# A change to a kernel

A Trainium2 kernel in raw Bass. Each change is traced through the code before it is run; then its result is given, and at the end why.

## The inputs

From the reference program:

~~~python
D_MODEL = 1024
BATCH = 1
SEQ = 256
DEPTH = 2
CHUNK = 64
N_META = 16
A_HEADS = 8
A_HEAD_DIM = 64
A_WIDTH = A_HEADS * A_HEAD_DIM
W_LORA = 64
A_LORA = 64
G_LORA = 128
A_IN = 3 * A_WIDTH + W_LORA + A_LORA + G_LORA
A_SPLITS = [A_WIDTH, 2 * A_WIDTH, 3 * A_WIDTH, 3 * A_WIDTH + W_LORA, 3 * A_WIDTH + W_LORA + A_LORA]
LNX_EPS = 64e-5
B_WIDTH = 512
CONV_WIDTH = 31
C_WIDTH = 512
POOL_WINDOWS = (2, 4, 8, 16)
C_GROUPS = len(POOL_WINDOWS)
C_GROUP_DIM = C_WIDTH // C_GROUPS
N_BRANCH = 3
IN_WIDTH = A_IN + 2 * B_WIDTH + C_WIDTH + N_BRANCH * D_MODEL
IN_SPLITS = [A_IN, A_IN + 2 * B_WIDTH, A_IN + 2 * B_WIDTH + C_WIDTH]
D_FF = 2816
N_EXPERTS = 8
TOP_K = 2
MOE_BLOCK = 256
N_DENSE = (DEPTH + 1) // 2
N_MOE = DEPTH // 2
RMS_EPS = 1e-6
LN_EPS = 1e-5
kernel_name = 'hybrid_stream_encoder_block'
~~~

The reference program's inputs, by name, type and shape:

~~~text
x: float32 [1, 256, 1024]
meta_tokens: float32 [16, 1024]
mix_norm_g: float32 [2, 1024]
w_in: float32 [2, 1024, 6400]
gate_b: float32 [2, 3072]
a_mu: float32 [2, 1792]
a_w0: float32 [2, 512]
a_w2: float32 [2, 64, 512]
a_a0: float32 [2, 512]
a_a2: float32 [2, 64, 512]
a_g2: float32 [2, 128, 512]
a_kk: float32 [2, 512]
a_ka: float32 [2, 512]
a_rk: float32 [2, 8, 64]
a_lnx_w: float32 [2, 512]
a_lnx_b: float32 [2, 512]
b_conv_w: float32 [2, 31, 1, 512]
b_conv_b: float32 [2, 512]
b_ln_g: float32 [2, 512]
b_ln_b: float32 [2, 512]
c_pool_w: float32 [2, 4, 128, 128]
c_scale: float32 [2, 512]
proj_a: float32 [2, 512, 1024]
proj_b: float32 [2, 512, 1024]
proj_c: float32 [2, 512, 1024]
w_out: float32 [2, 1024, 1024]
ffn_norm_g: float32 [2, 1024]
ffn_gate: float32 [1, 1024, 2816]
ffn_up: float32 [1, 1024, 2816]
ffn_down: float32 [1, 2816, 1024]
router_w: float32 [1, 1024, 8]
router_b: float32 [1, 8]
exp_gate: float32 [1, 8, 1024, 2816]
exp_up: float32 [1, 8, 1024, 2816]
exp_down: float32 [1, 8, 2816, 1024]
final_norm_g: float32 [1024]
~~~

## The kernel

This version passes the check below. Parts that the changes do not touch are left out, as marked.

~~~python
from contextlib import ExitStack
import numpy as np
import concourse.bass as bass
from concourse import mybir
F32 = mybir.dt.float32
F32R = mybir.dt.float32r
U8 = mybir.dt.uint8
I32 = mybir.dt.int32
ALU = mybir.AluOpType
ACT = mybir.ActivationFunctionType
AX_X = mybir.AxisListType.X
P = 128
D = 1024
KD = D // P
SEQ = 256
META = 16
T = META + SEQ
DEPTH = 2
HD = 64
NPAIR = 4
AW = NPAIR * P
A_TILES, C_TILES, B_TILES = 14, 4, 8
A_IN = A_TILES * P
TAPS = 31
PADC = 16
F = 2816
FT = F // P
E = 8
SLOTS = 128
PASSES = SEQ // SLOTS
FG = F // 256
SPLITS = 3
CHUNKS = [(0, META)] + [(META + i * HD, HD) for i in range(SEQ // HD)]
NCH = len(CHUNKS)
RMS_EPS, LN_EPS, LNX_EPS = 1e-6, 1e-5, 64e-5
DECAY = float(np.exp(-0.5))
COLS = dict(gate_b=(0, 24), w0=(24, 4), a0=(28, 4), mix_g=(32, 8), mu=(40, 14), kk=(54, 4), ka=(58, 4), rk=(62, 4),
            lnx_w=(66, 4), lnx_b=(70, 4), conv_b=(74, 4), b_g=(78, 4), b_b=(82, 4), c_scale=(86, 4), ffn_g=(90, 8))
NPAR = 98
CF = dict(ident=(0, 128), head_mean=(128, 128), d_mean=(256, 128), c_mean=(384, 128), strict64=(512, 128),
          incl64=(640, 64), strict16=(704, 32), incl16=(736, 16), inv_win=(752, 64), before=(816, 128),
          ones=(944, 128), slot=(1072, 128), eps=(1200, 3))
NCF = 1203
CU_SCAN = 0
CU_64 = T * NPAIR
CU_16 = CU_64 + 6 * 2 * 128
NCU = CU_16 + 4 * 2 * 32
ARENA = 30912
RING = 7
ERING = 22
EARLY = 8
UNIT = 1024
Z_ORDER = [12, 13, 4, 5, 6, 7, 0, 1, 2, 3, 8, 9, 10, 11] + [22, 23, 24, 25] + list(range(14, 22))
W_IN_UNITS = 26
MIX_UNITS = W_IN_UNITS + 3 * 4 * 3 + 8
FFN_UNITS = 11 * 4 + FT
MOE_UNIT0 = 2 * MIX_UNITS + FFN_UNITS
RAW = {l * (MIX_UNITS + FFN_UNITS) + W_IN_UNITS + 3 * i for l in range(DEPTH) for i in range(12)}
KIND_AT = [sum(w in RAW for w in range(u)) for u in range(MOE_UNIT0)]
E_SPLIT0 = MOE_UNIT0 - len(RAW)
def split_at(u):
    return u - KIND_AT[u]
def constants():
    f = np.zeros((P, NCF), np.float32)
    u = np.zeros((P, NCU), np.float32)
    def put(name, a):
        f[:a.shape[0], CF[name][0]:CF[name][0] + a.shape[1]] = a
# ... lines 68 to 84 left out
    put("inv_win", np.tile(np.concatenate([1.0 / np.minimum(np.arange(1, 17), 2 << j) for j in range(4)])[None], (P, 1)))
    put("before", i[:, None] < i[None])
    put("ones", np.ones((P, P)))
    put("slot", np.tile(i[None], (P, 1)))
    put("eps", np.tile(np.array([RMS_EPS, LN_EPS, LNX_EPS])[None], (P, 1)))
    starts = np.ones(T)
    starts[[o for o, _ in CHUNKS]] = 0
    u[:, CU_SCAN:CU_SCAN + NPAIR * T] = np.tile(starts, NPAIR)[None]
    return f, u
def build(nc, x, meta, w_in, lora, g2, pool_w, params, conv_w, proj_a, proj_b, proj_c, w_out,
          ffn_gate, ffn_up, ffn_down, router_w, router_b, exp_gate, exp_up, exp_down, final_g, const_f, const_u, out):
    ctx = ExitStack()
    with ctx:
        def sb(name, cols, dt=F32):
            return ctx.enter_context(nc.sbuf_tensor(name, [P, cols], dt))
        def sem(name):
            return ctx.enter_context(nc.semaphore(name))
        ps = ctx.enter_context(nc.psum_tensor("ps", [P, 8, 512], F32))
# ... lines 103 to 107 left out
        omka = sb("omka", NPAIR)
        taps = sb("taps", DEPTH * NPAIR * TAPS)
        lora_w = sb("lora_w", AW)
        g2_w = sb("g2_w", AW)
# ... lines 112 to 117 left out
        def take(n):
            v = arena[:, at[0]:at[0] + n]
            at[0] += n
            return v
# ... lines 122 to 139 left out
        glu = take(NPAIR * (T + TAPS - 1)).rearrange("p (j t) -> p j t", j=NPAIR)
        yB_flat = take(NPAIR * T)
        yB = yB_flat.rearrange("p (j t) -> p j t", j=NPAIR)
        yC = zc[:, :, PADC:]
        th2 = take(2 * T).rearrange("p (j t) -> p j t", j=2)
# ... lines 145 to 148 left out
        def cb(b, slot, w, rows, n=1):
            o = b * 4608 + slot * 512
            return region[0:rows, o:o + 4 * w].rearrange("p (j c) -> p j c", j=NPAIR)
# ... lines 152 to 189 left out
        def parts(o, n, buffers):
            return [[split[:, o + (2 * b + i) * n:o + (2 * b + i + 1) * n] for i in range(2)] for b in range(buffers)]
# ... lines 192 to 198 left out
        YBANK = {(0, 0): 0, (1, 0): 1, (0, 1): 2, (1, 1): 3}
        def c_(name, rows=P):
            return cf[0:rows, CF[name][0]:CF[name][0] + CF[name][1]]
        def p_(l, name, j=None):
            o, w = COLS[name]
            o += l * NPAR
            return par[:, o:o + w] if j is None else par[:, o + j:o + j + 1]
        def wide(ap, n):
            return ap.unsqueeze(2).broadcast_to([ap.shape[0], ap.shape[1], n])
        def block(buf, rows, j, o, n):
            return buf[0:rows, j * 2 * T + 2 * o:j * 2 * T + 2 * o + 2 * n]
        def halves(buf, part, h, o, n, chunks):
            v = buf[part, :].rearrange("p (j c) -> p j c", j=NPAIR)[:, :, 2 * o:2 * o + 2 * n * chunks]
            return v.rearrange("p j (c h n) -> p j c h n", h=2, n=n)[:, :, :, h]
        def cols(v, part, o, n, chunks):
            return v[part, :, o:o + n * chunks].rearrange("p j (c n) -> p j c n", n=n)
        ALLP, LOW, HIGH = slice(0, P), slice(0, HD), slice(HD, P)
        SPANS = [(0, META, 1), (META, HD, NCH - 1)]
# ... lines 217 to 236 left out
        lora_mixed, lora_act = sem("lora_mixed"), sem("lora_act")
        lora_ready, lora_taken = sem("lora_ready"), sem("lora_taken")
        gd_tanh, gd_done = sem("gd_tanh"), sem("gd_done")
        glu_done = sem("glu_done")
        kk_sq, kk_ss = sem("kk_sq"), sem("kk_ss")
        decay_log, decay_exp = sem("decay_log"), sem("decay_exp")
        bonus_in, bonus_ready = sem("bonus_in"), sem("bonus_ready")
        wkv_in = sem("wkv_in")
        pooled, pool_ready, pool_taken = sem("pooled"), sem("pool_ready"), sem("pool_taken")
        merge_ready, gate_done, merge_taken = sem("merge_ready"), sem("gate_done"), sem("merge_taken")
        out_ready = sem("out_ready")
        w_prod, w_dve, w_act = sem("w_prod"), sem("w_dve"), sem("w_act")
        x_init = sem("x_init")
        w_id = sem("w_id")
        conv_done = sem("conv_done")
        stat_ready = sem("stat_ready")
        stat_cen, stat_sq = sem("stat_cen"), sem("stat_sq")
        kk_floor = sem("kk_floor")
        root_done = sem("root_done")
        yb_lin, yb_tanh = sem("yb_lin"), sem("yb_tanh")
        yb_done, ya_done = sem("yb_done"), sem("ya_done")
        g_ready = sem("g_ready")
        hu_ready, hu_gate, hu_taken = sem("hu_ready"), sem("hu_gate"), sem("hu_taken")
        down_ready, down_taken = sem("down_ready"), sem("down_taken")
        tr_ready, tr_taken, res_taken = sem("tr_ready"), sem("tr_taken"), sem("res_taken")
        logit_ready, gap_ready, gap_exp = sem("logit_ready"), sem("gap_ready"), sem("gap_exp")
        sel_ready, pos_ready, route_done = sem("sel_ready"), sem("pos_ready"), sem("route_done")
        pick_ready, gather_ready, gather_taken = sem("pick_ready"), sem("gather_ready"), sem("gather_taken")
        moe_step = sem("moe_step")
        ering_in = [sem(f"ering_in{i}") for i in range(ERING)]
        w_hi = sem("w_hi")
# ... lines 268 to 274 left out
        CONST_DMAS = 4
        def c0_of(l):
            return 0 if l < DEPTH - 1 else META
        def levels(n):
            return 5 if n == HD else 3
        GROUPS = [[0, 1], [2, 3], [4]]
# ... lines 281 to 299 left out
        ORDER = wkv_schedule()
        prod_at = {key: i + 1 for i, key in enumerate(ORDER)}
        def taker(g):
            return "act" if g in ("TB", "TK", "TV", "TN", "R", "U", "Y") or g[0] == "W" else "dve"
# ... lines 304 to 307 left out
        def wkv_count(l, c, g):
            return l * len(ORDER) + prod_at[(c, g)]
        def taken(eng, l, c, g):
            if taker(g) == "act":
                eng.wait_ge(w_act, l * len(act_at) + act_at[(c, g)])
            else:
                eng.wait_ge(w_dve, l * len(dve_at) + dve_at[(c, g)])
        BANK = {"M1": 0, "M2": 1, "TB": 2, "TK": 3, "TV": 0, "TN": 1, "W": 2, "P": 3, "Q": 0, "R": 1, "U": 2, "Y": 3, "S": 0}
        def kind_of(g):
            return g[0] if g[0] in "WPQ" else g
        def before_in_bank(c, g):
            seq = [k for k in ORDER if k[0] % 2 == c % 2]
            for k in reversed(seq[:seq.index((c, g))]):
                if BANK[kind_of(k[1])] == BANK[kind_of(g)]:
                    return k
            return None
        def mr(b, which, rows):
            at_ = b * 4608 + S_MR * 512 + which * 256
            return region[0:rows, at_:at_ + 2 * rows].rearrange("p (j c) -> p j c", j=NPAIR)
        S_W, S_NT, S_X, S_XT, S_MAK, S_MR, S_V, S_B, S_K = range(9)
        blk = ctx.enter_context(nc.Block())
        @blk.sync
        def _(sp):
            def slot(u):
                return ring[:, (u % RING) * UNIT:(u % RING + 1) * UNIT]
            def unit(u, shape, src):
                if u >= RING:
                    before = u - RING
                    if before in RAW:
                        sp.wait_ge(raw_used, KIND_AT[before] + 1)
                    else:
                        sp.wait_ge(w_lo, split_at(before) + 1)
                dst = slot(u) if shape is None else slot(u).rearrange("p (k c) -> p k c", k=shape)
                sp.dma_start(dst, src).then_inc(ring_in[u % RING], 16)
            def columns(u, w, c):
                v = w.rearrange("(k p) c -> p k c", p=P)
                for h in range(2):
                    unit(u + h, 4, v[:, 4 * h:4 * h + 4, c:c + 256])
            def swiglu_units(u, wg, wu, wd):
                for g in range(FT // 2):
                    columns(u, wg, 256 * g)
                    columns(u + 2, wu, 256 * g)
                    u += 4
                for ft in range(FT):
                    unit(u, None, wd[ft * P:(ft + 1) * P, :])
                    u += 1
# ... lines 354 to 371 left out
            def expert_units(e, n):
                g_, u_, d_ = (w[bass.ds(e, 1)].rearrange("a r c -> (a r) c") for w in (wg, wu, wd))
                gv, uv = (w.rearrange("(k p) c -> p k c", p=P) for w in (g_, u_))
                for i in range(FFN_UNITS):
                    if not isinstance(n, int) or i >= ERING:
                        sp.wait_ge(e_split, i - ERING + 1 + n * FFN_UNITS)
                    elif i < EARLY:
                        sp.wait_ge(w_prod, DEPTH * len(ORDER))
                    elif i < EARLY + RING:
                        sp.wait_ge(w_lo, E_SPLIT0 - RING + (i - EARLY) + 1)
                    else:
# ... lines 383 to 385 left out
                    if i < 4 * FG:
                        g, r_ = divmod(i, 4)
                        v, h = ((gv, uv)[r_ // 2], r_ % 2)
                        sp.dma_start(dst.rearrange("p (k c) -> p k c", k=4), v[:, 4 * h:4 * h + 4, 256 * g:256 * g + 256]).then_inc(ering_in[i % ERING], 16)
# ... lines 390 to 396 left out
            with sp.register("passes") as passes:
                sp.reg_mov(passes, E)
                for q in range(1, PASSES):
                    with sp.Fori(0, E) as e:
                        count = sp.value_load(count_i[0:1, bass.ds(e, 1)].bitcast(I32))
                        with sp.If(count > q * SLOTS):
                            expert_units(e, sp.snap(passes))
                            sp.reg_add(passes, passes, 1)
# ... lines 405 to 409 left out
        def _(pool):
            pool.wait_ge(const_in, 16 * CONST_DMAS)
            pool.tensor_copy(cu[:, :], stage).then_inc(masks_done, 1)
            pool.wait_ge(masks_done, 1)
            pool.memset(za[:, :, 0:1], 0.0)
            pool.memset(zc[:, :, 0:PADC], 0.0)
            pool.memset(glu[:, :, 0:TAPS - 1], 0.0)
            for v in (bd_a, bd_b, bd_k, bd_v):
                pool.memset(v, 0.0)
            pool.memset(state, 0.0).then_inc(prep_done, 1)
            def small(l):
                pool.dma_start(lora_w[:, :], lora[l]).then_inc(small_in, 16)
                pool.dma_start(g2_w[:, :], g2[l]).then_inc(small_in, 16)
                pool.dma_start(pool_wt[:, :].rearrange("p (j d) -> p j d", j=NPAIR),
                               pool_w[l].rearrange("j c d -> c j d")).then_inc(small_in, 16)
            small(0)
            pool.dma_start(rout_w[:, :].rearrange("p (k e) -> p k e", e=E),
                           router_w[0].rearrange("(k p) e -> p k e", p=P)).then_inc(moe_in, 16)
            pool.dma_start(rout_b[:, :], router_b[0].partition_broadcast(P)).then_inc(moe_in, 16)
            def w_rest(first, last):
                for u in range(first, last):
                    if u in RAW:
                        continue
                    hi, lo = wsplit[split_at(u) % SPLITS]
                    pool.wait_ge(w_hi, split_at(u) + 1)
                    pool.tensor_tensor(lo, ring[:, (u % RING) * UNIT:(u % RING + 1) * UNIT], hi.bitcast(F32), ALU.subtract).then_inc(w_lo, 1)
            u = 0
            for l in range(DEPTH):
                if l > 0:
                    pool.wait_ge(h_ready, 2 * l + 1)
                    pool.memset(za[:, :, 0:1], 0.0)
                    pool.memset(zc[:, :, 0:PADC], 0.0)
                    pool.memset(glu[:, :, 0:TAPS - 1], 0.0)
                    for v in (bd_a, bd_b, bd_k, bd_v):
                        pool.memset(v, 0.0)
                    pool.memset(state, 0.0).then_inc(prep_done, 1)
                    small(l)
                w_rest(u, u + W_IN_UNITS)
                for grp in GROUPS:
                    for c in grp:
                        n = CHUNKS[c][1]
                        if c < 2:
                            pool.wait_ge(wkv_in, l + 1)
                        else:
                            pool.wait_ge(w_prod, wkv_count(l, c - 2, "S"))
                        eye = c_("ident", 2 * n)[:, 0:2 * n].unsqueeze(1).broadcast_to([2 * n, NPAIR, 2 * n])
                        pool.tensor_copy(cb(c % 2, 2, 2 * n, 2 * n), eye)
                        pool.tensor_copy(cb(c % 2, 3, 2 * n, 2 * n), eye).then_inc(w_id, 1)
                w_rest(u + W_IN_UNITS, u + MIX_UNITS)
                u += MIX_UNITS
                if l == 0:
                    w_rest(u, u + FFN_UNITS)
                    u += FFN_UNITS
            pool.wait_ge(h_ready, 2 * DEPTH)
            pool.dma_start(fg, final_g.partition_broadcast(P)).then_inc(moe_in, 16)
        @blk.tensor
        def _(pe):
# ... lines 467 to 469 left out
            def open_unit(u):
                if u in RAW:
                    pe.wait_ge(ring_in[u % RING], 16 * (u // RING + 1))
                else:
                    pe.wait_ge(w_lo, split_at(u) + 1)
                if u > 0:
                    release[0] = raw_used if u - 1 in RAW else split_used
                return ring[:, (u % RING) * UNIT:(u % RING + 1) * UNIT] if u in RAW else wsplit[split_at(u) % SPLITS]
            def mmu(*a, **k):
                ins = mm(*a, **k)
                if release[0] is not None:
                    ins.then_inc(release[0], 1)
                release[0] = None
                return ins
            def mm3(o, w, x, start, stop):
                mmu(o, w[0], x[0], start=start, stop=False)
                mm(o, w[0], x[1], start=False, stop=False)
                return mm(o, w[1], x[0], start=False, stop=stop)
            def tokens(c0):
                return lambda k: [v[:, k, c0:T] for v in xr]
            def column_pair(u, outs, rhs, ready=None):
                for h in range(2):
                    w = open_unit(u + h)
                    for i, o in enumerate(outs):
                        for k in range(4):
                            if ready is not None and i == 0:
                                ready(4 * h + k)
                            at_ = k * 256 + i * P
                            last = mm3(o, [v[:, at_:at_ + P] for v in w], rhs(4 * h + k),
                                       start=(h == 0 and k == 0), stop=(h == 1 and k == 3))
                        if h == 1:
                            yield i, last
            def ssq(m, c0):
                pe.wait_ge(sq_done, m + 1)
                for k in range(KD):
                    last = mm(ps[:, 7, 0:T - c0], c_("d_mean"), sq[:, k, c0:T], start=(k == 0), stop=(k == KD - 1))
                last.then_inc(ssq_ready, 1)
# ... lines 507 to 515 left out
            for l in range(DEPTH):
# ... lines 517 to 559 left out
                for c, g in ORDER:
# ... lines 561 to 568 left out
                    X, XT, NT, W = (cb(b, s, rows, rows) for s in (S_X, S_XT, S_NT, S_W))
                    V, B_, K_ = (cb(b, s, P, rows) for s in (S_V, S_B, S_K))
                    MAK = cb(b, S_MAK, rows, rows)
                    MRB, MRK = mr(b, 0, rows), mr(b, 1, rows)
                    R1, U = cb(b, S_XT, P, rows), cb(b, S_W, P, rows)
                    if g == "TN":
                        taken(pe, l, c, "M1")
                    elif kind == "W":
                        if g == "W1":
                            taken(pe, l, c, "TN")
                            pe.wait_ge(x_init, l * NCH + c + 1)
                        else:
                            taken(pe, l, c, f"P{int(g[1:]) - 1}")
                    elif kind == "P":
                        taken(pe, l, c, "W" + g[1:])
                        if g != "P1":
                            taken(pe, l, c, f"Q{int(g[1:]) - 1}")
                    elif g == "R":
                        taken(pe, l, c, "TV")
                        taken(pe, l, c, "M2")
                        if c > 0:
                            taken(pe, l, c - 1, "S")
                    elif g == "U":
                        taken(pe, l, c, "R")
                        taken(pe, l, c, f"P{levels(n)}")
                    elif g == "Y":
                        taken(pe, l, c, "U")
                    elif g == "S":
                        taken(pe, l, c, "TK")
                    for j in range(NPAIR):
                        if g == "M1":
                            last = mm(bank[0:rows, j * rows:(j + 1) * rows], block(bd_b, P, j, o, n), block(pair_ar, P, j, o, n), start=True, stop=True)
                        elif g == "M2":
                            last = mm(bank[0:rows, j * rows:(j + 1) * rows], block(bd_k, P, j, o, n), block(pair_ar, P, j, o, n), start=True, stop=True)
                        elif g in ("TB", "TK", "TV"):
                            src = {"TB": bd_b, "TK": bd_k, "TV": bd_v}[g]
                            last = nc.tensor.transpose(bank[0:rows, j * P:(j + 1) * P], block(src, P, j, o, n), ident)
                        elif g == "TN":
                            last = nc.tensor.transpose(bank[0:rows, j * rows:(j + 1) * rows], W[:, j, :], c_("ident", rows)[:, 0:rows])
                        elif kind == "W":
                            last = mm(bank[0:rows, j * rows:(j + 1) * rows], NT[:, j, :], X[:, j, :], start=True, stop=True)
                        elif kind == "P":
                            last = mm(bank[0:rows, j * rows:(j + 1) * rows], XT[:, j, :], W[:, j, :], start=True, stop=True)
                        elif kind == "Q":
                            last = mm(bank[0:rows, j * rows:(j + 1) * rows], W[:, j, :], XT[:, j, :], start=True, stop=True)
                        elif g == "R":
                            if c > 0:
                                mm(bank[0:rows, j * P:(j + 1) * P], block(bd_a, P, j, o, n), state[:, j, :], start=True, stop=False)
                            last = mm(bank[0:rows, j * P:(j + 1) * P], MAK[:, j, :], V[:, j, :], start=(c == 0), stop=True)
                        elif g == "U":
                            last = mm(bank[0:rows, j * P:(j + 1) * P], X[:, j, :], R1[:, j, :], start=True, stop=True)
                        elif g == "Y":
                            dst = bank[:, j * n:(j + 1) * n]
                            if c > 0:
                                mm(dst, state[:, j, :], block(pair_ar, P, j, o, n)[:, n:2 * n], start=True, stop=False)
                            mm(dst, U[:, j, :], MRB[:, j, :], start=(c == 0), stop=False)
                            last = mm(dst, V[:, j, :], MRK[:, j, :], start=False, stop=True)
                        else:
                            mm(bank[:, j * P:(j + 1) * P], B_[:, j, :], U[:, j, :], start=True, stop=False)
                            last = mm(bank[:, j * P:(j + 1) * P], K_[:, j, :], V[:, j, :], start=False, stop=True)
                    last.then_inc(w_prod, 1)
                for b in range(2):
                    for g in ("R", "U", "Y", "S"):
                        taken(pe, l, NCH - 1 - b, g)
                merge_i = 0
                for b, y in ((2, yC), (1, yB), (0, yA)):
                    if b == 1:
                        pe.wait_ge(yb_done, l + 1)
                    if b == 0:
                        pe.wait_ge(ya_done, l + 1)
                    for i in range(4):
                        if b == 2 and i == 0:
                            for j in range(NPAIR):
                                last = mm(ps[:, 4 + j, 0:T], c_("head_mean"), yA[:, j, :], start=True, stop=True)
                            last.then_inc(stat_ready, 1)
                        if b == 2 and i == 1:
                            pe.wait_ge(conv_done, l + 1)
                            pe.wait_ge(stat_cen, 2 * l + 1)
                            for j in range(NPAIR):
                                last = mm(ps[:, 4, 0:T], c_("c_mean"), yB[:, j, :], start=(j == 0), stop=(j == NPAIR - 1))
                            last.then_inc(stat_ready, 1)
                        if b == 2 and i == 2:
                            pe.wait_ge(stat_sq, 2 * l + 1)
                            pe.wait_ge(stat_cen, 2 * l + 2)
                            for j in range(NPAIR):
                                last = mm(ps[:, 4 + j, 0:T], c_("head_mean"), tm[0][:, j, :], start=True, stop=True)
                            last.then_inc(stat_ready, 1)
                        if b == 2 and i == 3:
                            pe.wait_ge(stat_sq, 2 * l + 2)
                            pe.wait_ge(root_done, 5 * l + 3)
                            for j in range(NPAIR):
                                last = mm(ps[:, 4, 0:T], c_("c_mean"), tm[1][:, j, :], start=(j == 0), stop=(j == NPAIR - 1))
                            last.then_inc(stat_ready, 1)
                        if b == 1 and i == 0:
                            pe.wait_ge(root_done, 5 * l + 4)
                            pe.wait_ge(gd_done, l + 1)
                            for j in range(NPAIR):
                                last = mm(ps[:, 4 + j, 0:T], g2_w[:, j * P:(j + 1) * P], za[:, 13, 1:T + 1], start=True, stop=True)
                            last.then_inc(g_ready, 1)
                        if merge_i >= 1:
                            pe.wait_ge(merge_taken, 24 * l + 2 * merge_i)
                        w = open_unit(u).rearrange("p (k c) -> p k c", k=NPAIR)
                        for t in range(2):
                            for k in range(NPAIR):
                                mmu(ps[:, 2 * t, 0:T - c0], w[:, k, t * P:(t + 1) * P], y[:, k, c0:T], start=(k == 0), stop=(k == NPAIR - 1))
                        for t, last in column_pair(u + 1, [ps[:, 1, 0:T - c0], ps[:, 3, 0:T - c0]], tokens(c0)):
                            last.then_inc(merge_ready, 1)
                        u += 3
                        merge_i += 1
                pe.wait_ge(merge_taken, 24 * (l + 1))
                for i in range(4):
                    for t, last in column_pair(u, [ps[:, 2 * i, 0:T - c0], ps[:, 2 * i + 1, 0:T - c0]], tokens(c0),
                                               None if i else lambda k: pe.wait_ge(m_lo, KD * l + k + 1)):
                        last.then_inc(out_ready, 1)
                    u += 2
                pe.wait_ge(h_ready, 2 * l + 2)
                ssq(2 * l + 1, c0)
                if l == 0:
                    for g in range(FT // 2):
# ... lines 688 to 722 left out
            pe.wait_ge(sel_ready, 1)
            mm(ps[:, 1, 0:E], c_("before"), sel[:, 0, :], start=True, stop=True)
            mm(ps[:, 1, E:2 * E], c_("ones"), sel[:, 0, :], start=True, stop=False)
            mm(ps[:, 1, E:2 * E], c_("before"), sel[:, 1, :], start=False, stop=True)
            mm(ps[:, 1, 2 * E:3 * E], c_("ones"), sel[:, 0, :], start=True, stop=False)
            mm(ps[:, 1, 2 * E:3 * E], c_("ones"), sel[:, 1, :], start=False, stop=True).then_inc(pos_ready, 1)
            pe.wait_ge(route_done, 1)
            def expert_pass(n, ahead=0):
# ... lines 731 to 741 left out
                def split_unit(i):
                    pe.wait_ge(e_split, n * FFN_UNITS + i + 1)
                    return wsplit[(E_SPLIT0 + i) % SPLITS]
                def hid_transpose(d):
                    pe.wait_ge(ehid_done, n * FG + d + 1)
                    if d >= 2:
                        pe.wait_ge(ehid_lo, n * FG + d - 1)
                    for t in range(2):
                        last = nc.tensor.transpose(ps[:, 2 + d % 2, t * P:(t + 1) * P], hid_t[:, (2 * d + t) * P:(2 * d + t + 1) * P], ident)
                    last.then_inc(ehid_tr, 1)
# ... lines 752 to 785 left out
                for h in range(2):
                    pe.wait_ge(y_taken, n * 2 + h + 1)
                    for tt in range(2):
                        mm(ps[:, YBANK[tt, h], :], pickT[:, tt * P:(tt + 1) * P], ye[:, h * 512:(h + 1) * 512],
                           start=True, stop=True).then_inc(scat_ready, 1)
            with pe.Fori(0, E) as e:
                expert_pass(e)
# ... lines 793 to 801 left out
        def _(act):
# ... lines 803 to 808 left out
            act.dma_start(stage, const_u).then_inc(const_in, 16)
            act.dma_start(taps[:, :].rearrange("p (l c) -> p l c", l=DEPTH), conv_w.rearrange("l p c -> p l c")).then_inc(const_in, 16)
            rounded = [0]
            def rounds(upto):
                for u in range(rounded[0], min(upto, MOE_UNIT0)):
                    if u in RAW:
                        continue
                    q = split_at(u)
                    act.wait_ge(ring_in[u % RING], 16 * (u // RING + 1))
                    if q >= SPLITS:
                        act.wait_ge(split_used, q - SPLITS + 1)
                    af(wsplit[q % SPLITS][0], ring[:, (u % RING) * UNIT:(u % RING + 1) * UNIT], ACT.Copy).then_inc(w_hi, 1)
                rounded[0] = max(rounded[0], upto)
            def squares(m, c0):
                act.wait_ge(h_ready, m + 1)
                af(sq[:, :, c0:T], hT[:, :, c0:T], ACT.Square).then_inc(sq_done, 1)
                act.wait_ge(ssq_ready, m + 1)
                af(nrm[:, c0:T], ps[:, 7, 0:T - c0], ACT.Sqrt, bias=eps(0)).then_inc(root_done, 1)
            def eps(i):
                return c_("eps")[:, i:i + 1]
            act.wait_ge(const_in, 16 * CONST_DMAS)
            unit0 = 0
            for l in range(DEPTH):
# ... lines 832 to 836 left out
                for s, j in enumerate(Z_ORDER):
                    rounds(min(unit0 + s // 2 * 2 + 4, unit0 + W_IN_UNITS))
                    act.wait_ge(z_ready, 26 * l + s + 1)
                    src = ps[:, s % 4, 0:T]
                    if j < A_TILES:
                        af(za[:, j, 1:T + 1], src, ACT.Copy).then_inc(z_taken, 1)
                    elif j < A_TILES + NPAIR:
                        af(glu[:, j - A_TILES, TAPS - 1:], src, ACT.Copy, scale=0.5).then_inc(z_taken, 1)
                    elif j < A_TILES + B_TILES:
                        af(yB[:, j - A_TILES - NPAIR, :], src, ACT.Tanh, scale=0.5).then_inc(z_taken, 1)
                    else:
                        af(zc[:, j - A_TILES - B_TILES, PADC:], src, ACT.Copy).then_inc(z_taken, 1)
                    if s == 5:
                        act.wait_ge(lora_mixed, l + 1)
                        af(th2[0:HD, 0, :], za[0:HD, 12, 1:T + 1], ACT.Tanh).then_inc(lora_act, 1)
                        af(za[:, 13, 1:T + 1], za[:, 13, 1:T + 1], ACT.Tanh, scale=0.5).then_inc(gd_tanh, 1)
                    if s == 9:
# ... lines 854 to 872 left out
                for j in range(NPAIR):
                    last = af(yC[:, j, :], ps[:, j, 0:T], ACT.Copy, scale=p_(l, "c_scale", j))
                last.then_inc(pool_taken, 1)
                unit0 += W_IN_UNITS
                rounds(unit0 + 3)
                for c, g in ORDER:
                    if taker(g) != "act":
                        continue
                    o, n = CHUNKS[c]
                    b = c % 2
# ... lines 883 to 886 left out
                    if kind == "W":
                        if g == "W1":
                            act.wait_ge(x_init, l * NCH + c + 1)
                        dst, src = cb(b, S_W, rows, rows), bank[0:rows, 0:4 * rows]
                    elif g == "TN":
                        dst, src = cb(b, S_NT, rows, rows), bank[0:rows, 0:4 * rows]
                    elif g == "Y":
                        dst, src = yA[:, :, o:o + n], bank[:, 0:4 * n]
                    else:
                        slot_ = {"TB": S_B, "TK": S_K, "TV": S_V, "R": S_XT, "U": S_W}[g]
                        dst, src = cb(b, slot_, P, rows), bank[0:rows, :]
                    af(dst, src.rearrange("p (j c) -> p j c", j=NPAIR), ACT.Copy).then_inc(w_act, 1)
                act.wait_ge(stat_cen, 2 * l + 1)
                af(tmp[0], tmp[2], ACT.Square).then_inc(stat_sq, 1)
                act.wait_ge(stat_cen, 2 * l + 2)
                af(tmp[1], tmp[3], ACT.Square).then_inc(stat_sq, 1)
                for i in range(24):
                    if i == 4:
                        act.wait_ge(stat_ready, 4 * l + 3)
                        af(tm[4], ps[:, 4:8, 0:T], ACT.Sqrt, bias=eps(2)).then_inc(root_done, 1)
                    if i == 6:
                        act.wait_ge(stat_ready, 4 * l + 4)
                        af(nrm, ps[:, 4, 0:T], ACT.Sqrt, bias=eps(1)).then_inc(root_done, 1)
                        act.wait_ge(yb_lin, l + 1)
                        af(tmp[1], yB_flat, ACT.Tanh, scale=0.5).then_inc(yb_tanh, 1)
                    rounds(unit0 + i // 2 * 3 + 5)
                    act.wait_ge(merge_ready, 24 * l + i + 1)
                    if i >= 2:
                        act.wait_ge(merge_taken, 24 * l + i - 1)
                    b = (2, 1, 0)[i // 8]
                    j = 8 * b + i % 8
                    af(th2[:, i % 2, c0:T], ps[:, 2 * (i % 2) + 1, 0:T - c0], ACT.Tanh, scale=0.5, bias=half[:, j:j + 1]).then_inc(gate_done, 1)
                for k in range(KD):
                    act.wait_ge(merge_taken, 24 * l + 17 + k)
                    af(xr[0][:, k, c0:T], merged[:, k, c0:T], ACT.Copy).then_inc(m_hi, 1)
                unit0 += 36
# ... lines 923 to 928 left out
                if l == 0:
                    for ft in range(FT):
                        rounds(min(unit0 + ft // 2 * 4 + 6, unit0 + 4 * FG))
                        act.wait_ge(hu_ready, ft + 1)
                        if ft >= 4:
# ... lines 934 to 936 left out
                    for ft in range(FT):
                        if ft < 4:
                            rounds(unit0 + min(ft, 1) + 1)
                        else:
                            rounds(unit0 + ft)
# ... lines 942 to 953 left out
            def expert_pass(n):
                def w_round(i):
                    act.wait_ge(split_used, n * FFN_UNITS + E_SPLIT0 + i - SPLITS + 1)
                    act.wait_ge(ering_in[i % ERING], 16 * (i // ERING + 1) + n * (16 * (FFN_UNITS // ERING)))
                    af(wsplit[(E_SPLIT0 + i) % SPLITS][0], eslots[i % ERING], ACT.Copy).then_inc(w_hi, 1)
# ... lines 959 to 965 left out
                for i in range(SPLITS, FFN_UNITS):
                    g, d = (i - 4) // 4, (i - 4 * FG) // 2
                    w_round(i)
                    if i % 4 == 0 and g < FG:
                        act.wait_ge(split_used, n * FFN_UNITS + E_SPLIT0 + 4 * g + 2)
                        af(eth[:, g % 2, :], ps[:, g % 2, 0:256], ACT.Tanh, scale=0.5).then_inc(egate_tanh, 1)
                    if d >= 0 and i % 2 == 0:
                        act.wait_ge(ehid_tr, n * FG + d + 1)
                        af(hid_s[d % 2][0], ps[:, 2 + d % 2, 0:256], ACT.Copy).then_inc(ehid_hi, 1)
# ... lines 975 to 994 left out
        def _(dve):
# ... lines 996 to 999 left out
            def mark(semaphore):
                counts[semaphore.name] = counts.get(semaphore.name, 0) + 1
                latest[:] = [semaphore, counts[semaphore.name]]
            def settle():
                dve.wait_ge(*latest)
            def op(ins):
                steps[0] += 1
                ins.then_inc(dve_step, 1)
                mark(dve_step)
                return steps[0]
            def link(ins):
                dve.wait_ge(dve_step, op(ins))
            def norm(m, g, l, c0):
                dve.wait_ge(root_done, 5 * l + (1 if m % 2 == 0 else 5))
# ... lines 1014 to 1016 left out
                for k in range(KD):
                    ins = v.scalar_tensor_tensor(nT[:, k, c0:T], hT[:, k, c0:T], p_(l, g, k), nrm[:, c0:T], ALU.mult, ALU.mult)
                    if m == 2 * DEPTH - 1:
                        ins.then_inc(n_f32, 1)
                        mark(n_f32)
                        continue
# ... lines 1023 to 1027 left out
            for i, (o, n) in enumerate(((0, META), (META, P), (META + P, P))):
                for h in range(2):
                    dve.wait_ge(xt_ready, 2 * i + h + 1)
                    done = h_ready if i == 2 and h == 1 else xt_taken
                    v.tensor_copy(hT[:, 4 * h:4 * h + 4, o:o + n],
                                  ps[:, 2 * i + h, :].rearrange("p (k t) -> p k t", k=4)[:, :, 0:n]).then_inc(done, 1)
                    mark(done)
            dve.wait_ge(h_ready, 1)
            for l in range(DEPTH):
# ... lines 1037 to 1039 left out
                settle()
                v.tensor_scalar(omka[:, :], p_(l, "ka"), -1.0, 1.0, ALU.mult, ALU.add).then_inc(half_done, 1)
                mark(half_done)
                norm(2 * l, "mix_g", l, 0)
                dve.wait_ge(half_done, l + 1)
                def mix(tiles, scratch):
                    a, n = tiles[0], len(tiles)
                    settle()
                    link(v.tensor_tensor(scratch[:, 0:n, :], za[:, a:a + n, 0:T], za[:, a:a + n, 1:T + 1], ALU.subtract))
                    settle()
                    for i, j in enumerate(tiles):
                        last = v.scalar_tensor_tensor(za[:, j, 1:T + 1], scratch[:, i, :], p_(l, "mu", j), za[:, j, 1:T + 1], ALU.mult, ALU.add)
                        if j != tiles[-1]:
                            op(last)
                    return last
# ... lines 1055 to 1083 left out
                W_ = T + PADC
# ... lines 1085 to 1118 left out
                for j in range(NPAIR):
                    last = op(v.tensor_scalar(tm[6][:, j, :], tm[4][:, j, :], p_(l, "ka", j), omka[:, j:j + 1], ALU.mult, ALU.add))
                dve.wait_ge(dve_step, last)
                settle()
# ... lines 1123 to 1127 left out
                settle()
                v.tensor_tensor(tm[5], tm[5], wide(p_(l, "rk"), T), ALU.mult).then_inc(bonus_in, 1)
                mark(bonus_in)
                dve.wait_ge(decay_exp, 3 * l + 3)
# ... lines 1132 to 1138 left out
                        op(v.tensor_tensor(halves(bd_b, part, h, o, n, k), cols(tm[4], part, o, n, k), cols(tm[0], part, o, n, k), ALU.mult))
                        op(v.tensor_tensor(halves(bd_k, part, h, o, n, k), cols(tm[6], part, o, n, k), cols(tm[0], part, o, n, k), ALU.mult))
                        op(v.tensor_copy(halves(bd_v, part, h, o, n, k), cols(zv, part, o, n, k)))
                    op(v.tensor_tensor(halves(pair_ar, ALLP, 0, o, n, k), cols(tm[3], ALLP, o, n, k), cols(tm[2], ALLP, o, n, k), ALU.mult))
                    op(v.tensor_tensor(halves(pair_ar, ALLP, 1, o, n, k), cols(zr, ALLP, o, n, k), cols(tm[1], ALLP, o, n, k), ALU.mult))
                settle()
                for j in range(NPAIR):
                    dve.wait_ge(z_taken, 26 * l + 23 + j)
                    last = op(v.scalar_tensor_tensor(glu[:, j, TAPS - 1:], yB[:, j, :], 1.0, glu[:, j, TAPS - 1:], ALU.add, ALU.mult))
                conv_last = [last] * NPAIR
                dve.wait_ge(bonus_ready, l + 1)
                settle()
                v.scalar_tensor_tensor(bonus, ps[:, 4:8, 0:T], float(HD), zv, ALU.mult, ALU.mult).then_inc(wkv_in, 1)
                mark(wkv_in)
                def conv(first, count):
                    for i in range(first, min(first + count, TAPS * NPAIR)):
                        k, j = divmod(i, NPAIR)
                        w = taps[:, l * NPAIR * TAPS + j * TAPS + k:][:, 0:1]
                        dve.wait_ge(dve_step, conv_last[j])
                        if k == 0:
                            ins = v.tensor_scalar(yB[:, j, :], glu[:, j, 0:T], w, p_(l, "conv_b", j), ALU.mult, ALU.add)
                        else:
                            ins = v.scalar_tensor_tensor(yB[:, j, :], glu[:, j, k:k + T], w, yB[:, j, :], ALU.mult, ALU.add)
                        if i == TAPS * NPAIR - 1:
                            ins.then_inc(conv_done, 1)
                            mark(conv_done)
                        else:
                            conv_last[j] = op(ins)
                tap = 0
                for c, g in ORDER:
                    if taker(g) != "dve" and g != "TN":
                        continue
                    o, n = CHUNKS[c]
                    b = c % 2
                    rows = 2 * n
                    kind = kind_of(g)
                    bank = ps[0:rows, 4 * b + BANK[kind], 0:4 * rows]
                    masks = (lambda lv: [cu[0:rows, (CU_64 if n == HD else CU_16) + (2 * lv + i) * rows:][:, 0:rows]
                                         .unsqueeze(1).broadcast_to([rows, NPAIR, rows]) for i in range(2)])
# ... lines 1178 to 1189 left out
                    else:
                        dve.wait_ge(w_prod, wkv_count(l, c, g))
                        if g in ("M1", "M2"):
# ... lines 1193 to 1200 left out
                            mark(w_dve)
                        elif kind in "PQ":
                            if g == "P1":
                                dve.wait_ge(x_init, l * NCH + c + 1)
                            i = 0 if kind == "P" else 1
                            settle()
                            v.copy_predicated(cb(b, (S_X, S_XT)[i], rows, rows), masks(int(g[1:]))[i], flat(bank)).then_inc(w_dve, 1)
                            mark(w_dve)
                        else:
                            full = flat(ps[:, 4 * b + BANK[kind], :])
                            if c > 0:
                                taken(dve, l, c - 1, "S")
                            settle()
                            link(v.tensor_tensor(state, state, full, ALU.add))
                            settle()
                            v.tensor_tensor(state, state, wide(chunk_decay[:, c, :], P), ALU.mult).then_inc(w_dve, 1)
                            mark(w_dve)
                    conv(tap, 2)
                    tap += 2
                conv(tap, TAPS * NPAIR)
                def merge(i):
                    j = i % KD
                    dve.wait_ge(merge_ready, 24 * l + i + 1)
                    dve.wait_ge(gate_done, 24 * l + i + 1)
                    prod = ps[:, 2 * (i % 2), 0:T - c0]
                    if i < KD:
                        settle()
                        v.scalar_tensor_tensor(merged[:, j, c0:T], th2[:, i % 2, c0:T], 1.0, prod, ALU.add, ALU.mult).then_inc(merge_taken, 1)
                        mark(merge_taken)
                    else:
                        settle()
                        link(v.scalar_tensor_tensor(th2[:, i % 2, c0:T], th2[:, i % 2, c0:T], 1.0, prod, ALU.add, ALU.mult))
                        if i % KD == 0:
                            dve.wait_ge(merge_taken, 24 * l + i)
                        settle()
                        v.tensor_tensor(merged[:, j, c0:T], merged[:, j, c0:T], th2[:, i % 2, c0:T], ALU.add).then_inc(merge_taken, 1)
                        mark(merge_taken)
                taken(dve, l, NCH - 1, "Y")
                dve.wait_ge(stat_ready, 4 * l + 1)
                settle()
                v.tensor_tensor(tm[2], yA, ps[:, 4:8, 0:T], ALU.subtract).then_inc(stat_cen, 1)
                mark(stat_cen)
                dve.wait_ge(conv_done, l + 1)
                dve.wait_ge(stat_ready, 4 * l + 2)
                settle()
                v.tensor_tensor(tm[3], yB, ps[:, 4, 0:T].unsqueeze(1).broadcast_to([P, NPAIR, T]), ALU.subtract).then_inc(stat_cen, 1)
                mark(stat_cen)
                for i in range(4):
                    merge(i)
                dve.wait_ge(root_done, 5 * l + 3)
                settle()
                link(v.reciprocal(tmp[4], tmp[4]))
                settle()
                link(v.tensor_tensor(tmp[2], tmp[2], tmp[4], ALU.mult))
                settle()
                for j in range(NPAIR):
                    last = op(v.tensor_scalar(tm[2][:, j, :], tm[2][:, j, :], p_(l, "lnx_w", j), p_(l, "lnx_b", j), ALU.mult, ALU.add))
                dve.wait_ge(dve_step, last)
                settle()
# ... lines 1260 to 1268 left out
                for j in range(NPAIR):
                    last = v.tensor_scalar(yB[:, j, :], tm[3][:, j, :], p_(l, "b_g", j), p_(l, "b_b", j), ALU.mult, ALU.add)
                last.then_inc(yb_lin, 1)
                mark(yb_lin)
# ... lines 1273 to 1330 left out
            link(v.tensor_tensor(lg, ps[:, 0, 0:2 * E].rearrange("p (i e) -> p i e", i=2), rout_b[:, :].unsqueeze(1).broadcast_to([P, 2, E]), ALU.add))
            def first_max(src, m, eq, first):
                settle()
                link(v.tensor_reduce(m, src, AX_X, ALU.max))
                settle()
                link(v.tensor_tensor(eq, src, both(m), ALU.is_equal))
                settle()
                for i in range(2):
                    last = op(v.tensor_tensor_scan(cnt1[:, i, :], c_("ones")[:, 0:E], eq[:, i, :], 0.0, ALU.mult, ALU.add))
                dve.wait_ge(dve_step, last)
                settle()
                link(v.scalar_tensor_tensor(first, cnt1, 1.0, eq, ALU.is_equal, ALU.mult))
# ... lines 1343 to 1381 left out
            def picks(e, pos, gates):
                for tt in range(2):
                    v.tensor_scalar(pick[:, tt, :], c_("slot"), pos[:, tt, bass.ds(e, 1)], None, ALU.is_equal)
                for tt in range(2):
                    last = v.tensor_scalar(pickw[:, tt, :], c_("slot"), pos[:, tt, bass.ds(e, 1)], gates[:, tt, bass.ds(e, 1)], ALU.is_equal, ALU.mult)
                last.then_inc(pick_ready, 1)
# ... lines 1388 to 1393 left out
                def w_rest(i):
                    hi, lo = wsplit[(E_SPLIT0 + i) % SPLITS]
                    dve.wait_ge(w_hi, n * FFN_UNITS + E_SPLIT0 + i + 1)
                    v.tensor_tensor(lo, eslots[i % ERING], hi.bitcast(F32), ALU.subtract).then_inc(e_split, 1)
# ... lines 1398 to 1441 left out
def kernel(**inputs):
# ... lines 1443 to 1445 left out
    def channels(v):
        return np.transpose(v.reshape(DEPTH, -1, P), (0, 2, 1))
# ... lines 1448 to 1461 left out
    for name, v in arrays.items():
        given[f"in_{name}"] = np.ascontiguousarray(v)
        args.append(nc.dram_tensor(f"in_{name}", v.shape, mybir.dt.from_np(v.dtype), kind="ExternalInput").ap())
    args.append(nc.dram_tensor("out_0", (1, SEQ, D), F32, kind="ExternalOutput").ap())
# ... lines 1466 to 1469 left out
~~~

## The check

Each version is built for the chip and then run in the instruction-level simulator with its race detector on. The run must end, and the outputs must be finite and agree with the reference within bounds. A version can fail by a data race, a semaphore race, a deadlock, NaN or inf, wrong values, a read of memory that it has not written, or a refusal by the build. The simulator fills memory that was never written with NaN and refuses most reads of bytes that still belong to an earlier tile.

## Change 1, to the kernel above

~~~diff
--- before.py
+++ after.py
@@ -29,6 +29,8 @@
 SLOTS = 128
 PASSES = SEQ // SLOTS
 FG = F // 256
+CONV_DVE = 2
+CONV_POOL = (2 * TAPS - 1) * (NPAIR - CONV_DVE)
 SPLITS = 3
 CHUNKS = [(0, META)] + [(META + i * HD, HD) for i in range(SEQ // HD)]
 NCH = len(CHUNKS)
@@ -249,6 +251,7 @@
         x_init = sem("x_init")
         w_id = sem("w_id")
         conv_done = sem("conv_done")
+        conv_pool = sem("conv_pool")
         stat_ready = sem("stat_ready")
         stat_cen, stat_sq = sem("stat_cen"), sem("stat_sq")
         kk_floor = sem("kk_floor")
@@ -445,8 +448,26 @@
                     pool.memset(state, 0.0).then_inc(prep_done, 1)
                     small(l)
                 w_rest(u, u + W_IN_UNITS)
+                done = l * CONV_POOL
                 for grp in GROUPS:
                     for c in grp:
+                        if c >= 2:
+                            for k in range((c - 2) * TAPS // 3, (c - 1) * TAPS // 3):
+                                for add in (False, True):
+                                    for j in range(CONV_DVE, NPAIR):
+                                        w = taps[:, l * NPAIR * TAPS + j * TAPS + k:][:, 0:1]
+                                        if done >= NPAIR - CONV_DVE:
+                                            pool.wait_ge(conv_pool, done - (NPAIR - CONV_DVE) + 1)
+                                        if k == 0 and not add:
+                                            ins = pool.tensor_scalar(yB[:, j, :], glu[:, j, 0:T], w, p_(l, "conv_b", j), ALU.mult, ALU.add)
+                                        elif not add:
+                                            ins = pool.tensor_scalar(th2[:, j - CONV_DVE, :], glu[:, j, k:k + T], w, None, ALU.mult)
+                                        elif k > 0:
+                                            ins = pool.tensor_tensor(yB[:, j, :], yB[:, j, :], th2[:, j - CONV_DVE, :], ALU.add)
+                                        else:
+                                            continue
+                                        ins.then_inc(conv_pool, 1)
+                                        done += 1
                         n = CHUNKS[c][1]
                         if c < 2:
                             pool.wait_ge(wkv_in, l + 1)
@@ -643,6 +664,7 @@
                             last.then_inc(stat_ready, 1)
                         if b == 2 and i == 1:
                             pe.wait_ge(conv_done, l + 1)
+                            pe.wait_ge(conv_pool, (l + 1) * CONV_POOL)
                             pe.wait_ge(stat_cen, 2 * l + 1)
                             for j in range(NPAIR):
                                 last = mm(ps[:, 4, 0:T], c_("c_mean"), yB[:, j, :], start=(j == 0), stop=(j == NPAIR - 1))
@@ -665,10 +687,10 @@
                             for j in range(NPAIR):
                                 last = mm(ps[:, 4 + j, 0:T], g2_w[:, j * P:(j + 1) * P], za[:, 13, 1:T + 1], start=True, stop=True)
                             last.then_inc(g_ready, 1)
-                        if merge_i >= 1:
-                            pe.wait_ge(merge_taken, 24 * l + 2 * merge_i)
                         w = open_unit(u).rearrange("p (k c) -> p k c", k=NPAIR)
                         for t in range(2):
+                            if merge_i >= 1:
+                                pe.wait_ge(merge_taken, 24 * l + 2 * merge_i - 1 + t)
                             for k in range(NPAIR):
                                 mmu(ps[:, 2 * t, 0:T - c0], w[:, k, t * P:(t + 1) * P], y[:, k, c0:T], start=(k == 0), stop=(k == NPAIR - 1))
                         for t, last in column_pair(u + 1, [ps[:, 1, 0:T - c0], ps[:, 3, 0:T - c0]], tokens(c0)):
@@ -900,6 +922,7 @@
                 af(tmp[0], tmp[2], ACT.Square).then_inc(stat_sq, 1)
                 act.wait_ge(stat_cen, 2 * l + 2)
                 af(tmp[1], tmp[3], ACT.Square).then_inc(stat_sq, 1)
+                act.wait_ge(conv_pool, (l + 1) * CONV_POOL)
                 for i in range(24):
                     if i == 4:
                         act.wait_ge(stat_ready, 4 * l + 3)
@@ -1151,15 +1174,15 @@
                 v.scalar_tensor_tensor(bonus, ps[:, 4:8, 0:T], float(HD), zv, ALU.mult, ALU.mult).then_inc(wkv_in, 1)
                 mark(wkv_in)
                 def conv(first, count):
-                    for i in range(first, min(first + count, TAPS * NPAIR)):
-                        k, j = divmod(i, NPAIR)
+                    for i in range(first, min(first + count, TAPS * CONV_DVE)):
+                        k, j = divmod(i, CONV_DVE)
                         w = taps[:, l * NPAIR * TAPS + j * TAPS + k:][:, 0:1]
                         dve.wait_ge(dve_step, conv_last[j])
                         if k == 0:
                             ins = v.tensor_scalar(yB[:, j, :], glu[:, j, 0:T], w, p_(l, "conv_b", j), ALU.mult, ALU.add)
                         else:
                             ins = v.scalar_tensor_tensor(yB[:, j, :], glu[:, j, k:k + T], w, yB[:, j, :], ALU.mult, ALU.add)
-                        if i == TAPS * NPAIR - 1:
+                        if i == TAPS * CONV_DVE - 1:
                             ins.then_inc(conv_done, 1)
                             mark(conv_done)
                         else:
@@ -1215,9 +1238,9 @@
                             settle()
                             v.tensor_tensor(state, state, wide(chunk_decay[:, c, :], P), ALU.mult).then_inc(w_dve, 1)
                             mark(w_dve)
-                    conv(tap, 2)
-                    tap += 2
-                conv(tap, TAPS * NPAIR)
+                    conv(tap, 1)
+                    tap += 1
+                conv(tap, TAPS * CONV_DVE)
                 def merge(i):
                     j = i % KD
                     dve.wait_ge(merge_ready, 24 * l + i + 1)
@@ -1241,6 +1264,7 @@
                 v.tensor_tensor(tm[2], yA, ps[:, 4:8, 0:T], ALU.subtract).then_inc(stat_cen, 1)
                 mark(stat_cen)
                 dve.wait_ge(conv_done, l + 1)
+                dve.wait_ge(conv_pool, (l + 1) * CONV_POOL)
                 dve.wait_ge(stat_ready, 4 * l + 2)
                 settle()
                 v.tensor_tensor(tm[3], yB, ps[:, 4, 0:T].unsqueeze(1).broadcast_to([P, NPAIR, T]), ALU.subtract).then_inc(stat_cen, 1)
~~~

### Trace

1. The hunks, in order.
- Constants: CONV_DVE = 2, CONV_POOL = 61 * 2 = 122.
- A new semaphore `conv_pool`.
- GpSimd: tap arithmetic for j = 2, 3 inside the GROUPS loop. It reads `glu`, `taps` and `par`, and writes `yB[:, 2..3]` and `th2[:, 0..1]`.
- PE: a `conv_pool` wait before the `c_mean` product over `yB`.
- PE: the `merge_taken` wait moves below `open_unit` and is split by t (banks 0 and 2).
- ScalarE: a `conv_pool` wait before the 24-step gate loop.
- VectorE: `conv` covers j = 0, 1 only, 62 steps, one per WKV step.
- VectorE: a `conv_pool` wait before `tm[3]`.

2. Count of increments. The slices are range(0, 10), range(10, 20) and range(20, 31) for c = 2, 3, 4, since 31//3 = 10, 62//3 = 20 and 93//3 = 31. All 31 taps appear once. Tap 0 gives two instructions, because its add pass meets `continue`; the other 30 give four each. 2 + 120 = 122, equal to CONV_POOL. Layer 1 starts at done = 122 and ends at 244, and the waiters ask for (l + 1) * 122.

3. Hazards within the GpSimd chain. Each instruction with index `done` waits for `done - 1`, meaning indices up to done - 2 have finished.
- Indices 0 and 1 write yB2 and yB3 with no wait.
- Index 2 (k = 1, th2_0) waits for 1; index 3 waits for 2.
- Index 4 (yB2 += th2_0) waits for 3, so indices 0 and 2 are complete.
- Index 6 (k = 2, overwriting th2_0) waits for 5, so the reader at index 4 is complete. Index 8 waits for 7, which covers index 6.
- Last: index 121 (k = 30, j = 3, add) waits for 120, which covers its product at 119.
- Layer 1: index 122 waits for 121.

Could index done - 1 satisfy the wait in place of done - 2? The Trainium skill gives the GpSimd queue as strict FIFO per core, and an instruction completes only when all eight cores are done; each core takes its share in order, so completions come in order. Partitions are the same in producer and consumer, and a semaphore wait stands between them anyway. One engine makes all increments, so no other source can meet the wait.

4. Are `glu` and `yB` ready before the first GpSimd tap? The engine first handles c = 0, 1, each with `pool.wait_ge(wkv_in, l + 1)`. VectorE increments `wkv_in` on `bonus`, after `settle()`, and the last marked op before it is the last of the four `glu` updates (`last = op(...)`). Those ops are in FIFO order, so all `glu` writes and the reads of the old tanh in `yB` are over. ScalarE's writes of `yB` were awaited through `z_taken`. Overwriting yB2 and yB3 with the tap sum is therefore ordered.

The left padding of `glu` was set by GpSimd itself. The `prep_done` increment sits on the later `state` memset; the `prep_done` wait is in left-out lines. The VectorE mix reads column 0 of `za`, set in the same memset run before that of `glu`, and does so before `wkv_in`. The passing code needs that order already. `taps` and `conv_b` lie behind `pool.wait_ge(const_in, 16 * CONST_DMAS)`.

5. Who else touches `th2`? Printed users are the lora tanh at s == 5 (`th2[0:HD, 0, :]`), the gate tanh, and `merge`. The lora value feeds a PE product, whose consumer leads into the decay; VectorE waits `decay_exp` 3l + 3 before building the pair operands and `wkv_in`. The PE's own read of `th2` is left out, but its product is an input to that decay, so it precedes `wkv_in`. The gate writes come after ScalarE's new `conv_pool` wait, and `merge` follows `gate_done`. In layer 1, GpSimd passes `h_ready` 3 and `wkv_in` 2, both made by VectorE after the last layer-0 merge, so the old reads are finished. Left-out lines may name `th2` elsewhere; nothing printed does so within the window.

6. Can `glu` or `th2` be overwritten while GpSimd is still reading? VectorE may reach `tm[2]`, and ScalarE `tmp[0]`, before `conv_pool` is full. `tm[0]`, `tm[2]` and `tm[3]` are used for the WKV operands while `glu` is already live, so they do not share its bytes. `th2` is a separate `take` of the arena. `merged` is written only after VectorE's `conv_pool` wait. Next-layer memsets of `glu` follow on GpSimd after `h_ready`.

7. Readers of yB2 and yB3. The PE `c_mean` product waits both `conv_done` and `conv_pool`; the VectorE subtraction does too; later uses of `yB` go through `yb_lin` and `yb_done`, which follow. Concurrent VectorE writes to yB0 and yB1 and GpSimd writes to yB2 and yB3 hit disjoint columns.

8. VectorE's reduced loop. i runs 0..61 with divmod by 2; i = 61 is tap 30, j = 1, and carries `conv_done`. Only `conv_last[0]` and `[1]` are used. `tap` advances by one per WKV step; the tail `conv(tap, 62)` takes the remainder, and an exhausted range is empty, so every step occurs once whatever the length of ORDER. The schedule itself is left out. The WKV steps still call `settle()`.

9. Split `merge_taken`. PE writes product bank 2t for merge step i = 2 * merge_i + t. Its previous user is step i - 2, whose take brings the count to 24l + 2 * merge_i - 1 + t, exactly the wait. For merge_i = 1: t = 0 waits for 1, t = 1 waits for 2. For merge_i = 11: 21 and 22. Does PE now write bank 0 while VectorE reads bank 2? Yes, but those are different banks, which the skill's PSUM rule allows. Gate banks 1 and 3 are written only after the t = 1 wait, and each take follows `gate_done`, so ScalarE has finished reading both. Placing `open_unit` first changes nothing circular: both waits precede the same first matmul, which still carries the release.

10. Deadlock. The taps wait only on GpSimd's own counter. The identity copies keep their old waits: `w_prod` of S for c - 2. The added work delays `w_id` but adds no dependence on another engine. The last taps lie before the wait for S of chunk 2, and ScalarE, PE and VectorE ask for the total only after their WKV loops, whose weights (`w_rest`) GpSimd handles after all groups, as before. ScalarE's new wait is already implied by `stat_cen` 2l + 2, so it adds no cycle.

11. Legality and values. All GpSimd operands are SBUF; the skill's ban concerns PSUM only. `tensor_scalar` takes fp32 [P, 1] scalars, and `None` as second scalar is a form already used on VectorE. The skill's pages do not spell out GpSimd `tensor_scalar`; plain elementwise work there is described. Product then add, instead of one fused step, changes at most fp32 rounding. Tap 0 includes the bias once. One semaphore more is used, and no buffer is added.

12. Weighing. No fault follows from the printed lines. The riskiest access is GpSimd's scratch use of `th2`, closed by `wkv_in` before it and `act.wait_ge(conv_pool, (l + 1) * CONV_POOL)` after it. Residual doubt lies in unseen uses of `th2` and builder acceptance of the GpSimd form. The forecast is a pass.

Verdict before the run: it passes the check (chance of passing: 87 in 100).

### Result

The version passed the check.

## Why change 1 passed

A near version was refused by the build:

~~~text
ValueError: I-1574: Engine Pool is invalid for TensorScalarPtr instruction. Must be DVE. A scalar_tensor_tensor runs only on the Vector engine (DVE), and the compiler refuses the program. Use nc.vector.scalar_tensor_tensor
  line 1482, in kernel: build(nc, *args)
  line 411, in build: @blk.gpsimd
  line 461, in _: ins = pool.scalar_tensor_tensor(yB[:, j, :], glu[:, j, k:k + T], w, yB[:, j, :], ALU.mult, ALU.add)
~~~

From that version to this one (the hunks that bear on the fault; 3 others are left out):

~~~diff
--- before.py
+++ after.py
@@ -448,18 +449,24 @@
                     small(l)
                 w_rest(u, u + W_IN_UNITS)
-                done = l * TAPS * (NPAIR - CONV_DVE)
+                done = l * CONV_POOL
                 for grp in GROUPS:
                     for c in grp:
                         if c >= 2:
                             for k in range((c - 2) * TAPS // 3, (c - 1) * TAPS // 3):
-                                for j in range(CONV_DVE, NPAIR):
-                                    w = taps[:, l * NPAIR * TAPS + j * TAPS + k:][:, 0:1]
-                                    if k == 0:
-                                        ins = pool.tensor_scalar(yB[:, j, :], glu[:, j, 0:T], w, p_(l, "conv_b", j), ALU.mult, ALU.add)
-                                    else:
-                                        pool.wait_ge(conv_pool, done - (NPAIR - CONV_DVE) + 1)
-                                        ins = pool.scalar_tensor_tensor(yB[:, j, :], glu[:, j, k:k + T], w, yB[:, j, :], ALU.mult, ALU.add)
-                                    ins.then_inc(conv_pool, 1)
-                                    done += 1
+                                for add in (False, True):
+                                    for j in range(CONV_DVE, NPAIR):
+                                        w = taps[:, l * NPAIR * TAPS + j * TAPS + k:][:, 0:1]
+                                        if done >= NPAIR - CONV_DVE:
+                                            pool.wait_ge(conv_pool, done - (NPAIR - CONV_DVE) + 1)
+                                        if k == 0 and not add:
+                                            ins = pool.tensor_scalar(yB[:, j, :], glu[:, j, 0:T], w, p_(l, "conv_b", j), ALU.mult, ALU.add)
+                                        elif not add:
+                                            ins = pool.tensor_scalar(th2[:, j - CONV_DVE, :], glu[:, j, k:k + T], w, None, ALU.mult)
+                                        elif k > 0:
+                                            ins = pool.tensor_tensor(yB[:, j, :], yB[:, j, :], th2[:, j - CONV_DVE, :], ALU.add)
+                                        else:
+                                            continue
+                                        ins.then_inc(conv_pool, 1)
+                                        done += 1
                         n = CHUNKS[c][1]
                         if c < 2:
@@ -916,4 +923,5 @@
                 act.wait_ge(stat_cen, 2 * l + 2)
                 af(tmp[1], tmp[3], ACT.Square).then_inc(stat_sq, 1)
+                act.wait_ge(conv_pool, (l + 1) * CONV_POOL)
                 for i in range(24):
                     if i == 4:
~~~

It could most easily have broken at the new GpSimd tap arithmetic, whose instruction has to be one that Pool may run. This version splits each tap after the first: `ins = pool.tensor_scalar(th2[:, j - CONV_DVE, :], glu[:, j, k:k + T], w, None, ALU.mult)`, then `ins = pool.tensor_tensor(yB[:, j, :], yB[:, j, :], th2[:, j - CONV_DVE, :], ALU.add)`.

The near version fused them as `pool.scalar_tensor_tensor(yB[:, j, :], glu[:, j, k:k + T], w, yB[:, j, :], ALU.mult, ALU.add)`. The build stopped at that line: "Engine Pool is invalid for TensorScalarPtr instruction. Must be DVE." The deciding rule, that a scalar_tensor_tensor runs only on VectorE, comes from the message.

The split needs scratch in `th2`, which the gate tanh also writes. `pool.wait_ge(wkv_in, l + 1)` orders the scratch after earlier use, and ScalarE's `act.wait_ge(conv_pool, (l + 1) * CONV_POOL)` orders the gate writes after it. A wait at index `done` for `done - 1` covers the product two indices earlier, for example 119 before 121. No run of a version with this split but without these waits is shown. ScalarE's wait is also implied by `stat_cen` 2l + 2, since VectorE waits for `conv_pool` before `tm[3]`.

On a chip. No chip run of this version is shown, and a pass in the simulator leaves that open.

The trace in hindsight. The forecast was right. Step 11 decides the build question: the operands and instruction forms are legal on GpSimd. It rested on the GpSimd form of `tensor_scalar`, which the result settles. Steps 3 and 5 decide the ordering.

Step 8 is false in "`tap` advances by one per WKV step": `if taker(g) != "dve" and g != "TN": continue` skips the other ScalarE steps, so it advances only on VectorE steps and TN. Step 1 has the same slip in "one per WKV step". The tail `conv(tap, TAPS * CONV_DVE)` still completes all 62. Step 10 is loose in "whose weights (`w_rest`)": the printed WKV products use no weight units, and the call after the groups, `w_rest(u + W_IN_UNITS, u + MIX_UNITS)`, serves the merge and output products; its point, that the taps come first, stands.

These counts hold: 122 increments, 119 to 121, waits 21 and 22. Step 5 (the lora product's reader) and step 6 (the place of the `tm` buffers) rested partly on left-out lines. The pass settles those doubts for the simulator only.

To carry over. When elementwise work moves from VectorE to GpSimd, check that each instruction kind is allowed on Pool: here a fused scalar_tensor_tensor was refused, while tensor_scalar and tensor_tensor built. If a fused step is split, check who else uses the scratch and which waits fence it on both sides.
